# A change to a kernel

A Trainium2 kernel in Tile. Each change is traced through the code before it is run; then its result is given, and at the end why.

## The inputs

From the reference program:

~~~python
D_MODEL = 1024
BATCH = 1
SEQ = 512
DEPTH = 1
D_BRANCH = 512
N_BRANCHES = 3
EPS = 1e-6
GMLP_CHUNK = 128
GMLP_GROUPS = 4
GMLP_GDIM = D_BRANCH // GMLP_GROUPS
GLA_HEADS = 4
GLA_DK = D_BRANCH // 2 // GLA_HEADS
GLA_DV = D_BRANCH // GLA_HEADS
GLA_GATE_RANK = 16
GLA_GATE_TAU = 16.0
GLA_CHUNK = 64
DSA_HEADS = 4
DSA_HDIM = D_BRANCH // DSA_HEADS
DSA_IDX_HEADS = 4
DSA_IDX_DIM = 64
DSA_QBLOCK = 128
DSA_TOPK_MAX = 256
N_BUCKETS = 32
MAX_DISTANCE = 128
N_GROUPS = 4
EXPERTS_PER_GROUP = 4
N_EXPERTS = N_GROUPS * EXPERTS_PER_GROUP
D_EXPERT = 256
TOPK_IN_GROUP = 2
IN_SIZES = (
    D_BRANCH, D_BRANCH,
    GLA_HEADS * GLA_DK, GLA_HEADS * GLA_DK,
    GLA_HEADS * GLA_DV, GLA_HEADS * GLA_DV,
    GLA_GATE_RANK,
    DSA_HEADS * DSA_HDIM, DSA_HEADS * DSA_HDIM, DSA_HEADS * DSA_HDIM,
    DSA_IDX_HEADS * DSA_IDX_DIM, DSA_IDX_DIM, DSA_IDX_HEADS,
    N_BRANCHES * D_MODEL,
)
N_IN = sum(IN_SIZES)
N_META = 16
BLOCK_Q = 128
META_PAD = BLOCK_Q - N_META
def setup_inputs(seed=0):
    out = dict(first_inputs(seed))
    for name, value in second_inputs(seed + 1).items():
        if name != "x":
            out[name + "_2"] = value
    return out
def setup_inputs(seed=0):
    import zlib
    import numpy as np
    out = dict(_drawn_inputs(seed))
    spreads = {}
    factors = {'gmlp_ln_g': 4.503,
     'gmlp_ln_b': 22.964,
     'gmlp_b_s': 2.959,
     'gla_b_gate': 6.052,
     'gla_norm_g': 3.163,
     'dsa_qnorm_g': 8.0,
     'dsa_knorm_g': 8.0,
     'b_branch_gate': 4.775,
     'b_group': 51.369,
     'b_router': 44.499,
     'b_forget_2': 4.888,
     'g_ffn2_post_2': 3.684,
     'rel_bias': 4.629}
    for name, (base, spread) in spreads.items():
        noise = np.random.default_rng([zlib.crc32(name.encode()), seed]).standard_normal(out[name].shape)
        drawn = base * np.exp(spread * noise) if base else spread * noise
        out[name] = __import__('jax').numpy.asarray(drawn.astype(out[name].dtype))
    for name, factor in factors.items():
        out[name] = (out[name] * factor).astype(out[name].dtype)
    return out
~~~

## The kernel

This version passes the check below. Parts that the changes do not touch are left out, as marked.

~~~python
import math
from contextlib import ExitStack
import numpy as np
import concourse.bass as bass
import concourse.tile as tile
from concourse import mybir
from concourse._compat import with_exitstack
import concourse._compat as _compat
def _quiet(msg, *args, **kwargs):
    pass
_compat.warn_once_per_call_stack = _quiet
try:
    _compat.log.warn_once_per_call_stack = _quiet
    bass.log.warn_once_per_call_stack = _quiet
except Exception:
    pass
F32 = mybir.dt.float32
F32R = mybir.dt.float32r
I32 = mybir.dt.int32
AF = mybir.ActivationFunctionType
OP = mybir.AluOpType
AX = mybir.AxisListType
S = 512
D = 1024
KT = 8
EPS = 1e-6
NMETA = 16
L2 = S + NMETA
FF = 2816
FT = FF // 128
VEC = {}
def _vec_layout():
    pos = 0
    for name, n in (
        ("c", 8), ("b_mod", 48), ("g_norm1", 8), ("g_norm2", 8), ("gla_norm_g", 1),
        ("dsa_qnorm_g", 1), ("dsa_knorm_g", 1), ("b_branch_gate", 24),
        ("g_ffn1_pre_2", 8), ("g_ffn1_post_2", 8), ("g_mix_pre_2", 8), ("g_mix_post_2", 8),
        ("g_ffn2_pre_2", 8), ("g_ffn2_post_2", 8), ("conv_w_2", 12),
    ):
        VEC[name] = (pos, n)
        pos += n
    return pos
NVEC = _vec_layout()
def _fm(w):
    k, n = w.shape
    return w.reshape(k // 128, 128, n // 128, 128).transpose(2, 1, 0, 3).reshape(n // 128, 128, k)
def _tm(w):
    k = w.shape[0]
    return w.reshape(k // 256, 2, 128, 512).transpose(0, 2, 1, 3).reshape(k // 256, 128, 1024)
def _t5_buckets(n):
    d = np.arange(n)
    large = 16 + (np.log(np.maximum(d, 16).astype(np.float32) / np.float32(16))
                  / np.float32(math.log(8.0)) * np.float32(16)).astype(np.int32)
    return np.where(d < 16, d, np.minimum(large, 31))
# ... lines 55 to 109 left out
        w = f[f"w_ffn{i}_in_2"][0].reshape(8, 128, 2, FT, 128)
        o[f"wf{i}"] = np.ascontiguousarray(w.transpose(3, 2, 1, 0, 4).reshape(2 * FT, 128, 1024))
        w = f[f"w_ffn{i}_out_2"][0]
        o[f"wo{i}"] = np.ascontiguousarray(
            w.reshape(FT, 128, 8, 128).transpose(2, 1, 0, 3).reshape(8, 128, FF))
    q, k, v, fg, cb, cc, ci, ga, gc = np.split(
        f["w_in_2"][0], np.cumsum([512, 512, 512, 8, 512, 512, 512, 1024]).tolist(), axis=1)
    fp = np.zeros((D, 128), np.float32)
    fp[:, :8] = fg
    parts = [_fm(fp), _fm(q), _fm(k), _tm(v)]
    cc, ci, cb = _fm(cc), _fm(ci), _fm(cb)
    for j in range(4):
        parts += [cc[j:j + 1], ci[j:j + 1], cb[j:j + 1]]
    for b, g in ((f["w_conv_branch_2"][0], gc), (f["w_attn_branch_2"][0], ga)):
        b = b.reshape(4, 128, 4, 2, 128).transpose(2, 1, 3, 0, 4).reshape(4, 128, 1024)
        g = _fm(g)
        for j in range(4):
            parts.append(b[j:j + 1])
            parts.append(g[2 * j:2 * j + 2])
    parts.append(_fm(f["w_out_2"][0]))
    o["wb"] = np.concatenate(parts, 0)
    o["meta"] = np.ascontiguousarray(f["meta_tokens_2"].T.reshape(8, 128, NMETA).transpose(1, 0, 2))
    o["b_forget"] = f["b_forget_2"].reshape(8, 1)
    o["cm"], o["lv"] = _consts()
    return o
def _consts():
    cm = np.zeros((128, 4, 128), np.float32)
    p = np.arange(128)
    cm[p, 0, p] = 1.0
    cm[p, 1, 127 - p] = 1.0
    cm[:, 2, :] = (p[None, :] >= p[:, None])
    cm[:, 3, :] = np.where(p[None, :] <= p[:, None], 0.0, -1e30)
    lv = np.zeros((128, 8, 128), np.float32)
    for i in range(7):
        h = 64 >> i
        s, t = p[:, None] // h, p[None, :] // h
        lv[:, i, :] = ((s % 2 == 0) & (t == s + 1))
    lv[p, 7, p] = 1
    return cm, lv
AHEAD = 250
BEHIND = 600
FETCH = 600
SPLIT = 100
NEG = -3.0e38
TAKEN = -3.4e38
@with_exitstack
def kernel_body(ctx: ExitStack, tc: tile.TileContext, A, out, dbg=None):
    nc = tc.nc
    ve, sc, te, gp, sy = nc.vector, nc.scalar, nc.tensor, nc.gpsimd, nc.sync
    cst = ctx.enter_context(tc.tile_pool(name="cst", bufs=1))
    wst = ctx.enter_context(tc.tile_pool(name="wst", bufs=3))
    psp = ctx.enter_context(tc.tile_pool(name="psp", bufs=4, space=bass.MemoryType.PSUM))
    drp = ctx.enter_context(tc.tile_pool(name="drp", bufs=1, space=bass.MemoryType.DRAM))
    def acc():
        return psp.tile([128, 512], F32, tag="acc", name="acc")
    def aux():
        return psp.tile([128, 512], F32, tag="aux", name="aux", bufs=3)
    def dump(name, ap):
        if dbg is not None and name in dbg:
            sy.dma_start(dbg[name], ap)
    vec = cst.tile([128, NVEC + 5], F32, name="vec")
    sy.dma_start(vec, A["vec"])
    def V(name, i=0, n=1):
        p = VEC[name][0]
        return vec[:, p + i:p + i + n]
    cm = cst.tile([128, 4, 128], F32, name="cm")
    sy.dma_start(cm, A["cm"])
    ident, anti, upper, caus = (cm[:, i, :] for i in range(4))
    io4 = vec[:, NVEC:NVEC + 4]
    slot = vec[:, NVEC + 4:NVEC + 5]
    ones_d = cst.tile([128, 1], F32, name="ones_d")
    ve.memset(ones_d, 1.0 / D)
    ones_h = cst.tile([128, 1], F32, name="ones_h")
    ve.memset(ones_h, 1.0 / 128)
    ones_1 = cst.tile([128, 128], F32, name="ones_1")
    ve.memset(ones_1, 1.0)
    background = []
    def wload(src, n=1024):
        for _ in range(2):
            if background:
                background.pop(0)()
        with tc.high_priority(offset=AHEAD):
            raw = wst.tile([128, 1024], F32, tag="raw", name="raw", bufs=4)
            sy.dma_start(raw[:, :n], src)
            hi = wst.tile([128, 1024], F32R, tag="whi", name="whi")
            sc.activation(hi[:, :n], raw[:, :n], AF.Copy)
            lo = wst.tile([128, 1024], F32R, tag="wlo", name="wlo")
            ve.tensor_tensor(lo[:, :n], raw[:, :n], hi[:, :n].bitcast(F32), OP.subtract)
        return hi, lo
    def split(hi, lo, src):
        sc.activation(hi, src, AF.Copy)
        ve.tensor_tensor(lo, src, hi.bitcast(F32), OP.subtract)
    def mm3(ps, wh, wl, xh, xl, first, last):
        te.matmul(ps, wh, xh, start=first, stop=False)
        te.matmul(ps, wh, xl, start=False, stop=False)
        te.matmul(ps, wl, xh, start=False, stop=last)
    def lin_fm(src, xh, xl, k0=0, kt=KT):
        wh, wl = wload(src)
        ps = acc()
        for k in range(kt):
            c = slice((k0 + k) * 128, (k0 + k + 1) * 128)
            mm3(ps, wh[:, c], wl[:, c], xh[:, k, :], xl[:, k, :], k == 0, k == kt - 1)
        return ps
    def lin_tm(srcs, xh, xl):
        pss = [acc() for _ in range(4)]
        n = 2 * len(srcs)
        for i, src in enumerate(srcs):
            wh, wl = wload(src)
            for j in range(2):
                k = 2 * i + j
                c = slice(j * 512, (j + 1) * 512)
                for t in range(4):
                    r = slice(t * 128, (t + 1) * 128)
                    te.matmul(pss[t], xh[:, k, r], wh[:, c], start=k == 0, stop=False)
                    te.matmul(pss[t], xl[:, k, r], wh[:, c], start=False, stop=False)
                    te.matmul(pss[t], xh[:, k, r], wl[:, c], start=False, stop=k == n - 1)
        return pss
    wa = A["wa"]
    wpos = [0]
    def wnext(n=1, arr=None):
        arr = wa if arr is None else arr
        p = wpos[0]
        wpos[0] += n
        return arr[p] if n == 1 else [arr[p + i] for i in range(n)]
    res = ctx.enter_context(tc.tile_pool(name="res", bufs=1))
    wk = ctx.enter_context(tc.tile_pool(name="wk", bufs=4))
    b1x = ExitStack()
    b1 = b1x.enter_context(tc.tile_pool(name="b1", bufs=1))
    def rtile(name):
        return res.tile([128, KT, L2], F32, name=name, tag="x")[:, :, NMETA:]
    def w(n=512):
        return wk.tile([128, L2], F32, tag="w", name="w")[:, :n]
    def wd(n=512):
        return wk.tile([128, L2], F32, tag="wd", name="wd", bufs=4)[:, :n]
    def small(n, tag, bufs=2):
        return wk.tile([128, n], F32, tag=tag, name=tag, bufs=bufs)
    def s8(name, dt=F32):
        return b1.tile([128, 4, 512], dt, tag="s8", name=name, bufs=10)
    cact = cst.tile([128, 8], F32, name="cact")
# ... lines 249 to 251 left out
    mod = cst.tile([128, 48], F32, name="mod")
    def modulation(macc, i):
        for k in range(8):
            raw = wst.tile([128, 1024], F32, tag="raw", name="raw", bufs=4)
            sy.dma_start(raw, A["wmod"][i, k])
            if k == 0:
                ve.tensor_scalar(macc, raw, cact[:, k:k + 1], None, OP.mult)
            else:
                ve.scalar_tensor_tensor(macc, raw, cact[:, k:k + 1], macc, OP.mult, OP.add)
        ps = aux()
        for j in range(8):
            te.matmul(ps[:, j:j + 1], macc[:, j * 128:(j + 1) * 128], ones_1[:, 0:1], start=True, stop=True)
        ve.tensor_tensor(mod[:, i * 8:(i + 1) * 8], ps[:, :8], V("b_mod", i * 8, 8), OP.add)
    xt = rtile("xt")
    sy.dma_start(xt, A["xT"])
    def rsqrt_cols(dst, st, n, eps=EPS):
        x = small(16, "rq_x")[:, :n]
        t = small(16, "rq_t")[:, :n]
        ve.tensor_scalar(x, st, eps, None, OP.add)
        ve.tensor_scalar(t.bitcast(I32), x.bitcast(I32), 1, None, OP.logical_shift_right)
        ve.tensor_scalar(dst.bitcast(I32), t.bitcast(I32), -1.0, float(0x5F3759DF), OP.mult, OP.add)
        for _ in range(3):
            ve.tensor_tensor(t, dst, dst, OP.mult)
            ve.scalar_tensor_tensor(t, t, -0.5, x, OP.mult, OP.mult)
            ve.scalar_tensor_tensor(dst, t, 1.5, dst, OP.add, OP.mult)
    def sq_sum(st, src, col, first, last, w=w):
        sq = w()
        sc.activation(sq, src, AF.Square)
        for t in range(4):
            te.matmul(st[:, t:t + 1], sq[:, t * 128:(t + 1) * 128], col, start=first and t == 0,
                      stop=last and t == 3)
    def spread(cols, w=w):
        dg = w()
        for t in range(4):
            ve.tensor_scalar(dg[:, t * 128:(t + 1) * 128], ident, cols[:, t:t + 1], None, OP.mult)
        ps = aux()
        te.matmul(ps, ones_1, dg, start=True, stop=True)
        return ps
    def stat():
        return psp.tile([128, 16], F32, tag="st", name="st", bufs=1)
    hh = b1.tile([128, KT, S], F32R, name="hh", tag="hh")
    hl = b1.tile([128, KT, S], F32R, name="hl", tag="hl")
    def mod_norm(xt, hh, hl, g, sh, scl, each=None):
# ... lines 295 to 300 left out
        av = cst.tile([128, 8], F32, name="av" + g)
# ... lines 302 to 309 left out
    for i in (1, 0):
        modulation(b1.tile([128, 1024], F32, tag="t4a", name="macc"), i)
# ... lines 312 to 319 left out
    iw = b1.tile([128, 4, 4], F32, name="iw")
    pw = aux()
    for t in range(4):
        te.matmul(pw[:, t * 4:t * 4 + 4], misc[96:100, t * 128:(t + 1) * 128], ident[96:100, 96:100],
                  start=True, stop=True)
    ve.tensor_copy(iw, pw[:, :16].rearrange("p (a b) -> p a b", a=4))
    gw2 = wd(256)
# ... lines 327 to 329 left out
    lgate = b1.tile([128, 4, 256], F32, tag="t4b", name="lgate")
    for t in range(4):
        pz = aux()
        te.matmul(pz[:, :256], misc[64:80, t * 128:(t + 1) * 128], gw2[64:80, :], start=True, stop=True)
        ve.tensor_tensor(lgate[:, t, :], pz[:, :256], gbg, OP.add)
    rb = cst.tile([32, 4], F32, name="rb")
# ... lines 336 to 338 left out
    pl = aux()
    te.matmul(pl[0:4, :384], rb, bkt[0:32, 0:384], start=True, stop=True)
    line = w()
    ve.tensor_copy(line[0:4, 0:384], pl[0:4, :384])
    linedr = drp.tile([4, 384], F32, name="linedr")
    sy.dma_start(linedr, line[0:4, 0:384])
    dtp = b1.tile([128, 4, 256], F32, tag="t4a", name="dtp")
    for h in range(4):
# ... lines 347 to 349 left out
        pd = aux()
        te.matmul(pd[:, :256], anti, hank[:, 0:256], start=True, stop=True)
        ve.tensor_copy(dtp[:, h, :], pd[:, :256])
    masks = [caus]
    for i in range(1, 4):
        n = (i + 1) * 128
        score = b1.tile([128, 512], F32, tag="mk", name="score", bufs=3)
        for h in range(4):
            b = 64 * (h % 2)
            pr = aux()
            te.matmul(pr[:, :n], iq[b:b + 64, h // 2, i * 128:n], ik[b:b + 64, :n], start=True, stop=True)
            r = wd()
            sc.activation(r[:, :n], pr[:, :n], AF.Relu)
            if h == 0:
                ve.tensor_scalar(score[:, :n], r[:, :n], iw[:, i, h:h + 1], None, OP.mult)
            else:
                ve.scalar_tensor_tensor(score[:, :n], r[:, :n], iw[:, i, h:h + 1], score[:, :n],
                                        OP.mult, OP.add)
        gp.affine_select(out=score[:, i * 128:n], in_=score[:, i * 128:n], compare_op=OP.is_ge,
                         fill=NEG, base=0, pattern=[[-1, 128]], channel_multiplier=1)
        m8 = small(8, "m8")
        with tc.high_priority(offset=-BEHIND):
            for _ in range(16):
                ve.max(out=m8, in_=score[:, :n])
# ... lines 374 to 395 left out
    for i in range(4):
        n = (i + 1) * 128
        py = psp.tile([128, 512], F32, tag="st", name="py", bufs=1)
        for h in range(4):
            pl = aux()
            te.matmul(pl[:, :n], q8[:, h, i * 128:n], k8[:, h, :n], start=True, stop=True)
            lg = wd()
            ve.scalar_tensor_tensor(lg[:, :n], pl[:, :n], 128 ** -0.5, masks[i][:, :n], OP.mult, OP.add)
            a = max(n - 256, 0)
            ve.tensor_tensor(lg[:, a:n], lg[:, a:n], dtp[:, h, 256 - (n - a):], OP.add)
            mx = small(1, "mx")
            ve.tensor_reduce(mx, lg[:, :n], AX.X, OP.max, negate=True)
            sm = small(1, "sm")
            sc.activation(lg[:, :n], lg[:, :n], AF.Exp, bias=mx, accum_out=sm)
# ... lines 410 to 421 left out
    def bg_piece(i, n, k):
        raw, macc = bg[:, k % 3, :], bg[:, 3, :]
        sy.dma_start(raw, A["wmod"][i, k][:, n * 512:(n + 1) * 512])
        if k == 0:
            ve.tensor_scalar(macc, raw, cact[:, k:k + 1], None, OP.mult)
        else:
            ve.scalar_tensor_tensor(macc, raw, cact[:, k:k + 1], macc, OP.mult, OP.add)
        if k == 7:
            ps = aux()
            for j in range(4):
                te.matmul(ps[:, j:j + 1], macc[:, j * 128:(j + 1) * 128], ones_1[:, 0:1], start=True, stop=True)
            m = i * 8 + n * 4
            ve.tensor_tensor(mod[:, m:m + 4], ps[:, :4], V("b_mod", m, 4), OP.add)
    for i in (2, 4, 3, 5):
        for n in range(2):
            for k in range(8):
                background.append(lambda i=i, n=n, k=k: bg_piece(i, n, k))
    def gelu2(dst, ps):
        t = w()
        sc.activation(t, ps, AF.Square)
        ve.tensor_scalar(t, t, 0.044715, 1.0, OP.mult, OP.add)
        ve.tensor_tensor(t, t, ps, OP.mult)
        sc.activation(t, t, AF.Tanh, scale=math.sqrt(2.0 / math.pi))
        ve.scalar_tensor_tensor(dst, t, 1.0, ps, OP.add, OP.mult)
# ... lines 446 to 454 left out
    rc = small(16, "rc")
    rsqrt_cols(rc[:, 0:4], mv.rearrange("p (t two) -> p t two", two=2)[:, :, 1], 4, 4 * EPS)
    gl = s8("gl")
    sy.dma_start(gl[:, 0, :], A["gmlp_ln"][0:1, :].to_broadcast([128, 512]))
# ... lines 459 to 469 left out
    for g in range(4):
        ps = aux()
        for c in range(4):
            te.matmul(ps[:, c * 128:(c + 1) * 128], uv[:, 4 + c, g * 128:(g + 1) * 128],
                      gl[:, 3, g * 128:(g + 1) * 128], start=True, stop=True)
        y = w()
        ve.tensor_tensor(y.rearrange("p (c t) -> p c t", c=4), ps.rearrange("p (c t) -> p c t", c=4),
# ... lines 477 to 479 left out
    lv = cst.tile([128, 8, 128], mybir.dt.uint8, name="lv")
    lvf = wst.tile([128, 1024], F32, tag="raw", name="lvf", bufs=4)
# ... lines 482 to 484 left out
    for i in range(4):
        ps = lin_fm(wnext(), hh, hl)
        sc.activation(gqk[:, i, :], ps, AF.Copy, scale=0.125 if i < 2 else 1.0)
    sr = s8("sr")
    for i in range(4):
# ... lines 490 to 496 left out
    bbh = cst.tile([128, 24], F32, name="bbh")
    ve.tensor_scalar(bbh, V("b_branch_gate", 0, 24), 0.5, None, OP.mult)
    merged = rtile("merged")
    def branch(n, yh, yl, fin=None):
        for j in range(4):
            bh, bl = wload(wnext())
            for i in range(2):
# ... lines 504 to 506 left out
                sc.activation(th, pg, AF.Tanh, bias=bbh[:, n * 8 + m:n * 8 + m + 1], scale=0.5)
                pu = acc()
                for k in range(4):
                    c = slice((i * 4 + k) * 128, (i * 4 + k + 1) * 128)
                    mm3(pu, bh[:, c], bl[:, c], yh[:, k, :], yl[:, k, :], k == 0, k == 3)
                if n == 0:
                    ve.scalar_tensor_tensor(merged[:, m, :], th, 1.0, pu, OP.add, OP.mult)
                else:
                    ve.scalar_tensor_tensor(th, th, 1.0, pu, OP.add, OP.mult)
                    ve.tensor_tensor(merged[:, m, :], merged[:, m, :], th, OP.add)
# ... lines 517 to 527 left out
    for ti in range(2):
        ps = aux()
        for c in range(4):
            te.matmul(ps[:, c * 128:(c + 1) * 128], lgate[:, c, ti * 128:(ti + 1) * 128], upper,
                      start=True, stop=True)
        sc.activation(bcum[:, ti, :], ps, AF.Copy)
    T16 = 1.0 / 16
    kt = b1.tile([128, 4, 256], F32, tag="t4b", name="kt")
    eb = b1.tile([128, 2, 4], F32, name="eb")
    am = s8("am")
    gp.memset(am, 0.0)
    for ti in range(2):
# ... lines 540 to 555 left out
        for lev in range(8):
            if lev < 7:
                h = 64 >> lev
                z = wd()
                z4, b4, q4, k4 = (t.rearrange("p (n two h) -> p n two h", two=2, h=h) for t in (z, b, q, k))
                mid = b4[:, :, 0, h - 1:h].to_broadcast([128, 256 // h, h])
                ve.tensor_tensor(z4[:, :, 0, :], mid, b4[:, :, 0, :], OP.subtract)
# ... lines 563 to 566 left out
                zk = zq = z
            else:
                zk, zq = k, q
            for hd in range(2):
                r = slice(64 * hd, 64 * hd + 64)
                ps = aux()
                for c in range(4):
                    cc = slice(c * 128, (c + 1) * 128)
                    te.matmul(ps[:, cc], zk[r, cc], zq[r, cc], start=True, stop=True)
                ve.copy_predicated(am[:, 2 * ti + hd, :].rearrange("p (c t) -> p c t", c=4),
                                   lv[:, lev, None, :].to_broadcast([128, 4, 128]),
                                   ps.rearrange("p (c t) -> p c t", c=4))
    states = [None]
    for c in range(3):
        ps = aux()
        for hd in range(4):
            te.matmul(ps[64 * (hd % 2):64 * (hd % 2) + 64, (hd // 2) * 128:(hd // 2 + 1) * 128],
                      kt[:, c, hd * 64:(hd + 1) * 64], gv[:, c, hd * 128:(hd + 1) * 128],
                      start=True, stop=True)
        sn = b1.tile([128, 2, 128], F32, name="state", tag="state", bufs=3)
        if c == 0:
            ve.tensor_copy(sn, ps[:, :256].rearrange("p (a d) -> p a d", a=2))
        else:
            for ti in range(2):
                ve.scalar_tensor_tensor(sn[:, ti, :], states[c][:, ti, :], eb[:, ti, c:c + 1],
# ... lines 592 to 594 left out
    gng = cst.tile([128, 1], F32, name="gng")
    ve.tensor_scalar(gng, V("gla_norm_g"), 0.5, None, OP.mult)
    for hd in range(4):
        ps = aux()
        r = slice(64 * (hd % 2), 64 * (hd % 2) + 64)
        for c in range(4):
            cc = slice(c * 128, (c + 1) * 128)
            te.matmul(ps[:, cc], gv[:, c, hd * 128:(hd + 1) * 128], am[:, hd, cc], start=True, stop=c == 0)
            if c:
                te.matmul(ps[:, cc], states[c][r, hd // 2, :], qh[r, hd // 2, cc], start=False, stop=True)
        st = stat()
        sq_sum(st, ps, ones_h, True, True, wd)
        o = wd()
        ve.scalar_tensor_tensor(o, ps, gng, sr[:, hd, :], OP.mult, OP.mult)
# ... lines 609 to 622 left out
    SLOTS = 640 + 256
    disp = drp.tile([SLOTS, 1028], F32, name="disp")
    outr = drp.tile([SLOTS, 1024], F32, name="outr")
    mox = ExitStack()
    mo = mox.enter_context(tc.tile_pool(name="mo", bufs=1))
    def big(name, dt=F32R):
        return mo.tile([128, 4, 1024], dt, tag="big", name=name, bufs=4)
    def hrow():
        return mo.tile([128, 1028], F32, tag="ht", name="ht", bufs=2)
    def mt(name, *shape):
        return mo.tile([128, *shape], F32, name=name)
# ... lines 634 to 637 left out
    hres = res.tile([128, KT, L2], F32, name="hres", tag="x")
# ... lines 639 to 646 left out
    before = mt("before", 128)
    ve.tensor_tensor(before, upper, ident, OP.subtract)
    a2 = cst.tile([128, 8], F32, name="a2")
# ... lines 650 to 655 left out
    hall = mo.tile([128, 4, 1028], F32, name="hall")
    prt = psp.tile([128, 96], F32, tag="st", name="prt", bufs=1)
    tot = w()
    for m in range(KT):
# ... lines 660 to 663 left out
        if m == 0:
            sc.activation(tot, xm, AF.Square)
        else:
            sc.activation(sq, xm, AF.Square)
            if m < KT - 1:
                ve.tensor_tensor(tot, tot, sq, OP.add)
        for t in range(4):
            te.matmul(prt[:, t * 20:t * 20 + 20], xm[:, t * 128:(t + 1) * 128], wra[:, m, :],
                      start=m == 0 and t == 0, stop=False)
        for s_, f in ((tot, m == KT - 2), (sq, m == KT - 1)):
            for t in range(4 if f else 0):
                te.matmul(prt[:, 80 + t:81 + t], s_[:, t * 128:(t + 1) * 128], ones_d, start=False,
                          stop=m == KT - 1 and t == 3)
        pt = aux()
        for t in range(4):
# ... lines 679 to 711 left out
        return m
    goh = mt("goh", 4, 4)
    gm = first_of(lg[:, :, 0:4], goh, "g", 4)
    pp = aux()
    gflat = goh.rearrange("p t g -> p (t g)")
    te.matmul(pp[:, 0:16], ones_1, gflat, start=True, stop=True)
    te.matmul(pp[:, 16:32], before, gflat, start=True, stop=True)
    cp = mt("cp", 8, 4)
    ve.tensor_copy(cp, pp[:, 0:32].rearrange("p (t g) -> p t g", t=8))
    for t in range(1, 4):
        ve.tensor_tensor(cp[:, 4 + t, :], cp[:, 4 + t, :], cp[:, t - 1, :], OP.add)
        ve.tensor_tensor(cp[:, t, :], cp[:, t, :], cp[:, t - 1, :], OP.add)
    cnt, pos = cp[:, 3, :], cp[:, 4:8, :]
    moh, t4 = mt("moh", 4), mt("t4", 4)
    def dot4(dst, a, b):
        ve.tensor_tensor(t4, a, b, OP.mult)
        ve.tensor_reduce(dst, t4, AX.X, OP.add)
    b44 = lambda v: v[:, None, :].to_broadcast([128, 4, 4])
    key, km = mt("key", 4), mt("km", 1)
    ve.scalar_tensor_tensor(key, cnt, 4.0, io4, OP.mult, OP.subtract)
    ve.tensor_reduce(km, key, AX.X, OP.max)
    ve.tensor_scalar(moh, key, km, None, OP.is_equal)
    gidx = mt("gidx", 1)
    dot4(gidx, moh, io4)
    tabi = mo.tile([128, 8], I32, name="tabi")
    tab0 = mo.tile([128, 1], I32, name="tab0")
    ve.tensor_scalar(tab0, gidx, 24.0, None, OP.mult)
    gmm, pid = mt("gmm", 4, 4), mt("pid", 4)
    ve.tensor_tensor(gmm, goh, b44(moh), OP.mult)
    ve.scalar_tensor_tensor(gmm, pos, -4096.0, gmm, OP.add, OP.mult)
    ve.tensor_reduce(pid, gmm, AX.X, OP.add)
    ptk = [wd(256).bitcast(F32R) for _ in range(4)]
    for t in range(4):
        ve.tensor_scalar(ptk[t], io, pid[:, t:t + 1], None, OP.is_equal)
    rcb = w()
    for t in range(4):
        ve.tensor_scalar(rcb[:, t * 128:(t + 1) * 128], ones_1, rc4[:, t:t + 1], None, OP.mult)
    WHY = "the index of a group times its pieces, from a one-hot row"
    SPE = [mybir.EngineType.SP]
    def group_of(ap):
        return nc.values_load(ap, engines=SPE, min_val=0, max_val=72, skip_runtime_bounds_check_because=WHY)
    xd = big("xd").rearrange("p (h a) (b s) -> p h (a b) s", h=2, b=4)
    rawa = big("rawa", F32)
    NROW = 3
    CYC = ["a0", "a1", "a2", "a3"] + ["raw"] * 4 + ["b0", "b1", "b2", "b3"] + ["row"] * NROW
    npc = [0]
    rawb = [None]
    def wraw(src):
        tag = CYC[npc[0] % len(CYC)]
        npc[0] += 1
        if tag == "raw":
            raw = wst.tile([128, 1024], F32, tag=tag, name="raw", bufs=4)
        elif tag == "row":
            raw = mo.tile([128, 1024], F32, tag=tag, name="raw", bufs=NROW)
        else:
            if rawb[0] is None and tag[0] == "b":
                rawb[0] = big("rawb", F32)
            raw = (rawa if tag[0] == "a" else rawb[0])[:, int(tag[1]), :]
        with tc.high_priority(offset=FETCH):
            sy.dma_start(raw, src)
        return raw
    def wsplit(raw):
        with tc.high_priority(offset=SPLIT):
            hi = wst.tile([128, 1024], F32R, tag="whi", name="whi")
            lo = wst.tile([128, 1024], F32R, tag="wlo", name="wlo")
            split(hi, lo, raw)
        return hi, lo
    def piece(g, e, i):
        return A["we"][bass.ds(g + (e * 6 + i), 1)].rearrange("o p c -> (o p) c")
    g0 = group_of(tab0[0:1, 0:1])
    early = [wraw(piece(g0, 0, i)) for i in range(4)]
    ps = aux()
    for t in range(4):
        te.matmul(ps[:, 0:256], rcb[:, t * 128:(t + 1) * 128], ptk[t].bitcast(F32), start=t == 0, stop=t == 3)
    rcrow = w(256)
    sc.activation(rcrow, ps[:, 0:256], AF.Copy)
    for k in range(KT):
        ps = acc()[:, 0:256]
        c = slice(k * 128, (k + 1) * 128)
        for t in range(4):
            te.matmul(ps, xth[:, t, c], ptk[t], start=t == 0, stop=False)
            te.matmul(ps, xtl[:, t, c], ptk[t], start=False, stop=t == 3)
        xn = w(256)
        ve.scalar_tensor_tensor(xn, ps, a2[:, k:k + 1], rcrow, OP.mult, OP.mult)
        sc.activation(xd[:, 0, k, :], xn, AF.Identity, bias=sh2[:, k:k + 1])
        ve.scalar_tensor_tensor(xd[:, 1, k, :], xn, sh2[:, k:k + 1], xd[:, 0, k, :].bitcast(F32), OP.add, OP.subtract)
    tab = mt("tab", 8)
# ... lines 799 to 830 left out
    ve.tensor_reduce(tab[:, 6:7], nov, AX.X, OP.add)
    ve.tensor_copy(tabi[:, 0:7], tab[:, 0:7])
    lt, df = mt("lt", 4, 4), mt("df", 4)
    ve.tensor_tensor(df, base, osl, OP.subtract)
# ... lines 835 to 841 left out
    plci = mo.tile([128, 4], I32, name="plci")
# ... lines 843 to 861 left out
    sc.activation(w2, w2, AF.Exp)
    ve.tensor_scalar(w1, w2, 1.0, None, OP.add)
    ve.reciprocal(w1, w1)
    ve.scalar_tensor_tensor(w1, w1, 0.5, pg, OP.mult, OP.mult)
    ve.tensor_tensor(w2, w2, w1, OP.mult)
    ve.tensor_tensor(o1, o1, w1.to_broadcast([128, 4, 4]), OP.mult)
    ve.tensor_tensor(o2, o2, w2.to_broadcast([128, 4, 4]), OP.mult)
    ve.tensor_tensor(o1, o1, o2, OP.add)
    rows = [mo.tile([128, 1024], F32, tag="row", name=n, bufs=NROW) for n in ("ra2", "rsh2")]
    for cols, r in zip((a2, sh2), rows):
        for n in range(2):
            sc.activation(r[:, n * 512:(n + 1) * 512], spread(cols[:, n * 4:n * 4 + 4]), AF.Copy)
    sct = []
    ve.tensor_copy(hall[:, :, 1024:1028], o1)
    for t in range(4):
        h = hall[:, t, 0:1024]
        ve.scalar_tensor_tensor(h, h, rc4[:, t:t + 1], rows[0], OP.mult, OP.mult)
        ve.tensor_tensor(h, h, rows[1], OP.add)
        sct.append(gp.indirect_dma_start(
            out=disp, out_offset=bass.IndirectOffsetOnAxis(ap=plci[:, t:t + 1], axis=0),
            in_=hall[:, t, :], in_offset=None))
        for u in range(t):
            tc.declare_no_dep(sct[t].ins, sct[u].ins, reason="places are distinct")
    pcb = aux()
    for s in range(2):
        for t in range(4):
            te.matmul(pcb[:, s * 4:s * 4 + 4], ptk[t][:, s * 128:(s + 1) * 128].bitcast(F32), o1[:, t, :],
                      start=t == 0, stop=t == 3)
    cb0 = mt("cb0", 2, 4)
    ve.tensor_copy(cb0, pcb[:, 0:8].rearrange("p (s e) -> p s e", s=2))
    def load_tile(r0):
        xj = hrow()
        gp.dma_start(xj, disp[r0:r0 + 128, :])
        cb = mo.tile([128, 4], F32, tag="cb", name="cb", bufs=3)
        ve.tensor_copy(cb, xj[:, 1024:1028])
        xx = mo.tile([128, 2, KT, 128], F32R, tag="xx", name="xx", bufs=2)
        xh, xl = xx[:, 0], xx[:, 1]
        for n in range(2):
            pt = aux()
            for j in range(4):
                te.transpose(pt[:, j * 128:(j + 1) * 128], xj[:, n * 512 + j * 128:n * 512 + (j + 1) * 128], ident)
            split(xh[:, 4 * n:4 * n + 4, :], xl[:, 4 * n:4 * n + 4, :], pt.rearrange("p (k t) -> p k t", k=4))
        return xh, xl, cb
    def gate_up(raws, tiles, e):
        banks = [aux() for _ in tiles]
        for i, raw in enumerate(raws):
            wh, wl = wsplit(raw() if callable(raw) else raw)
            for j in range(2):
                k = 2 * i + j
                c = slice(j * 512, (j + 1) * 512)
                for ps, (xh, xl, _) in zip(banks, tiles):
                    te.matmul(ps, xh[:, k, :], wh[:, c], start=k == 0, stop=False)
                    te.matmul(ps, xl[:, k, :], wh[:, c], start=False, stop=False)
                    te.matmul(ps, xh[:, k, :], wl[:, c], start=False, stop=k == 7)
        acts = []
        for ps, (_, _, cb) in zip(banks, tiles):
            a = w(256)
            sc.activation(a, ps[:, 0:256], AF.Tanh, scale=0.5)
            ve.scalar_tensor_tensor(a, a, 1.0, ps[:, 0:256], OP.add, OP.mult)
            ve.scalar_tensor_tensor(a, a, cb[:, e:e + 1], ps[:, 256:512], OP.mult, OP.mult)
            acts.append(a)
        return acts
    def down(raws, acts, outs, e):
        parts = []
        for a in acts:
            pt = psp.tile([128, 256], F32, tag="st", name="pat", bufs=1)
            for j in range(2):
                te.transpose(pt[:, j * 128:(j + 1) * 128], a[:, j * 128:(j + 1) * 128], ident)
            ah = mo.tile([128, 2, 128], F32R, tag="ah", name="eah", bufs=2)
            al = mo.tile([128, 2, 128], F32R, tag="al", name="eal", bufs=2)
            split(ah, al, pt.rearrange("p (k t) -> p k t", k=2))
            parts.append((ah, al))
        for k, raw in enumerate(raws):
            wh, wl = wsplit(raw())
            for (ah, al), po in zip(parts, outs):
                for n in range(2):
                    c = slice(n * 512, (n + 1) * 512)
                    f, l = e == 0 and k == 0, e == 3 and k == 1
                    te.matmul(po[n], ah[:, k, :], wh[:, c], start=f, stop=False)
                    te.matmul(po[n], al[:, k, :], wh[:, c], start=False, stop=False)
                    te.matmul(po[n], ah[:, k, :], wl[:, c], start=False, stop=l)
    def store(po, r0):
        ot = hrow()
        for n in range(2):
            sc.activation(ot[:, n * 512:(n + 1) * 512], po[n], AF.Copy)
        sc.dma_start(outr[r0:r0 + 128, :], ot[:, 0:1024])
    def further(j):
        g = group_of(tabi[0:1, 4 + j:5 + j])
        t = load_tile(640 + 128 * j)
        po = [acc(), acc()]
        def rw(e, i):
            raw = wst.tile([128, 1024], F32, tag="raw", name="raw", bufs=4)
            sy.dma_start(raw, piece(g, e, i))
            return raw
        for e in range(4):
            acts = gate_up([lambda i=i: rw(e, i) for i in range(4)], [t], e)
            down([lambda i=i: rw(e, 4 + i) for i in range(2)], acts, [po], e)
        store(po, 640 + 128 * j)
    nover = nc.values_load(tabi[0:1, 6:7], min_val=0, max_val=2,
                           skip_runtime_bounds_check_because="at most two tiles can remain")
    with tc.If(nover > 0):
        further(0)
        with tc.If(nover > 1):
            further(1)
    gs = [g0, None, None, None]
    tiles = [[(xd[:, 0, :, s * 128:(s + 1) * 128], xd[:, 1, :, s * 128:(s + 1) * 128], cb0[:, s, :])
              for s in range(2)], None, None, None]
    outs = [None] * 4
    pend = None
    yts = []
    for p in range(4):
        for e in range(4):
            if e == 0 and p:
                gs[p] = group_of(tabi[0:1, p:p + 1])
            raws = early if p == e == 0 else [lambda i=i: wraw(piece(gs[p], e, i)) for i in range(4)]
            acts = gate_up(raws, tiles[p], e)
            if pend:
                pend()
            if e == 1 and p < 3:
                tiles[p + 1] = [load_tile(256 + 128 * p)]
            def pend(p=p, e=e, acts=acts):
                if e == 0:
                    outs[p] = [[acc(), acc()] for _ in tiles[p]]
                down([lambda i=i: wraw(piece(gs[p], e, 4 + i)) for i in range(2)], acts, outs[p], e)
                if e == 3 and p < 3:
                    for j, po in enumerate(outs[p]):
                        store(po, 128 * j if p == 0 else 128 + 128 * p)
            if p == 3 and e == 1:
                for t in range(4):
                    yts.append(hall[:, t, :])
                    gp.indirect_dma_start(out=hall[:, t, 0:1024], out_offset=None, in_=outr,
                                          in_offset=bass.IndirectOffsetOnAxis(ap=plci[:, t:t + 1], axis=0))
                plast = wd().bitcast(F32R)
                ve.tensor_scalar(plast, spread(plc), slot, None, OP.is_equal)
    banks = {}
    def back(k):
        ps = banks[k] = acc() if k < 2 else aux()
        for t in range(4):
            te.matmul(ps[:, t * 128:(t + 1) * 128], yts[t][:, k * 128:(k + 1) * 128], ident,
                      start=t == 0, stop=False)
    for k in range(5):
        back(k)
    pend()
    xx = mo.tile([128, 2, 1024], F32R, tag="xx", name="oo", bufs=2)
    oh, ol = xx[:, 0], xx[:, 1]
    for n in range(2):
        c = slice(n * 512, (n + 1) * 512)
        split(oh[:, c], ol[:, c], outs[3][0][n])
    def x2(k):
        if k not in banks:
            back(k)
        ps, c = banks[k], slice(k * 128, (k + 1) * 128)
        te.matmul(ps, oh[:, c], plast, start=False, stop=False)
        te.matmul(ps, ol[:, c], plast, start=False, stop=True)
        ve.scalar_tensor_tensor(x1[:, k, :], ps, mod[:, 40 + k:41 + k], x1[:, k, :], OP.mult, OP.add)
    for k in range(KT):
        x2(k)
    mox.close()
    dump("x2", x1)
    toks = [(16, 144), (144, 272), (272, 400), (400, 528), (0, 16)]
    def halves(n):
        return [(0, 264), (264, 528)] if n == L2 else [(0, n)]
    def lin2(outs, xh, xl, n, m=128):
        hs = halves(n)
        pss = [[acc() for _ in hs] for _ in outs]
        nk = sum(k for _, k in outs[0])
        k0 = 0
# ... lines 1029 to 1039 left out
    def sq2(tot, src, k):
        if k == 0:
            sc.activation(tot, src, AF.Square)
        else:
            sq = w(tot.shape[1])
            sc.activation(sq, src, AF.Square)
            ve.tensor_tensor(tot, tot, sq, OP.add)
    def rstd2(tot, n, eps=EPS):
        st = stat()
        ts = toks if n == L2 else [(a - 16, b - 16) for a, b in toks[:4]]
        for t, (a, b) in enumerate(ts):
            a2_ = min(a, n - 128)
# ... lines 1052 to 1059 left out
        for a, b in halves(n):
            ps = aux()
            te.matmul(ps[:, 0:b - a], ones_1, dg[:, a:b], start=True, stop=True)
            out.append((ps, (a, b)))
        return rc, out
    def pre_norm(h, g, uh, ul, n, pool):
        tot = w(n)
        for k in range(KT):
            sc.activation(uh[:, k, :], h[:, k, :], AF.Copy, scale=V(g, k))
            ve.scalar_tensor_tensor(ul[:, k, :], h[:, k, :], V(g, k), uh[:, k, :].bitcast(F32), OP.mult, OP.subtract)
            sq2(tot, h[:, k, :], k)
        rc, rs = rstd2(tot, n)
        row = pool.tile([128, n], F32, name="rsrow", tag="rsrow")
        for ps, (a, b) in rs:
            sc.activation(row[:, a:b], ps[:, 0:b - a], AF.Copy)
        return rc, row
    def post_norm(h, y, tot, g, n, eps):
        _, rs = rstd2(tot, n, eps)
        for k in range(KT):
            t = w(n)
            for ps, (a, b) in rs:
                ve.scalar_tensor_tensor(t[:, a:b], y[:, k, a:b], g[:, k:k + 1], ps[:, 0:b - a], OP.mult, OP.mult)
            ve.tensor_tensor(h[:, k, :], h[:, k, :], t, OP.add)
    def ffn(i, h, n):
        gh = cst.tile([128, 8], F32, name=f"gh{i}")
        ve.tensor_scalar(gh, V(f"g_ffn{i}_post_2", 0, 8), 0.5, None, OP.mult)
        with tc.tile_pool(name=f"ffn{i}", bufs=1) as fp:
            uh = fp.tile([128, KT, n], F32R, name="uh")
            ul = fp.tile([128, KT, n], F32R, name="ul")
            _, rs = pre_norm(h, f"g_ffn{i}_pre_2", uh, ul, n, fp)
            ah = fp.tile([128, FT, n], F32R, name="fah")
            al = fp.tile([128, FT, n], F32R, name="fal")
            for j in range(FT):
                wf = A[f"wf{i}"]
                if j == 0:
                    pa, pb = lin2([[(wf[2 * j], 8)], [(wf[2 * j + 1], 8)]], uh, ul, n)
                else:
                    (pa,) = lin2([[(wf[2 * j], 8)]], uh, ul, n)
                t, t2 = w(n), w(n)
# ... lines 1099 to 1108 left out
            y = fp.tile([128, KT, n], F32, name="fy", tag="uh")
# ... lines 1110 to 1121 left out
    with tc.tile_pool(name="at", bufs=1) as at:
        uh = at.tile([128, KT, L2], F32R, name="auh", tag="uh")
        ul = at.tile([128, KT, L2], F32R, name="aul", tag="ul")
        rc, rs = pre_norm(hres, "g_mix_pre_2", uh, ul, L2, at)
        rr = rs[:, NMETA:]
        def wb1():
            return [(wnext(1, wb), 8)]
        rh, rl = uh[:, :, NMETA:], ul[:, :, NMETA:]
        bf = cst.tile([8, 1], F32, name="bf")
# ... lines 1131 to 1142 left out
        nF = at.tile([8, L2], F32, name="nF")
        ve.tensor_tensor_scan(nF, one8[0:8], fn_[0:8], 0.0, OP.mult, OP.add)
        q8 = at.tile([128, 4, S], F32, name="aq")
# ... lines 1146 to 1148 left out
        k8 = at.tile([128, 4, L2], F32, name="ak")
# ... lines 1150 to 1153 left out
        v8 = at.tile([128, 5, 512], F32, name="av8")
        pss = [acc() for _ in range(4)] + [aux()]
        for i, src in enumerate(wnext(4, wb)):
            wh, wl = wload(src)
            for j in range(2):
                k = 2 * i + j
                c = slice(j * 512, (j + 1) * 512)
                for ps, (a, b) in zip(pss, toks):
                    o = ps[0:b - a, :]
                    te.matmul(o, uh[:, k, a:b], wh[:, c], start=k == 0, stop=False)
                    te.matmul(o, ul[:, k, a:b], wh[:, c], start=False, stop=False)
                    te.matmul(o, uh[:, k, a:b], wl[:, c], start=False, stop=k == 7)
        for t, (ps, (a, b)) in enumerate(zip(pss, toks)):
            sc.activation(v8[0:b - a, t, :], ps[0:b - a, :], AF.Copy, scale=rc[0:b - a, t:t + 1])
        yh = at.tile([128, 4, S], F32R, name="yah2")
        yl = at.tile([128, 4, S], F32R, name="yal2")
        for h in range(8):
            r = slice(64 * (h % 2), 64 * (h % 2) + 64)
            se = at.tile([8, 128], F32, name="se2", tag="se2", bufs=2)
            ve.tensor_copy(se, ident[0:8, h:h + 1].to_broadcast([8, 128]))
            fr = at.tile([128, L2], F32, name="fr", tag="fr", bufs=2)
            for a, b in ((0, 264), (264, 528)):
                ps = aux()
                te.matmul(ps[:, 0:264], se, nF[:, a:b], start=True, stop=True)
                sc.activation(fr[:, a:b], ps[:, 0:264], AF.Copy)
            py = psp.tile([128, 512], F32, tag="st", name="py", bufs=1)
            for i in range(4):
                n = NMETA + (i + 1) * 128
                qi = q8[r, h // 2, i * 128:(i + 1) * 128]
                lg = wd(L2)
                for a, b in ([(0, n)] if n <= 512 else [(0, 264), (264, 528)]):
                    ps = aux()
                    te.matmul(ps[:, 0:b - a], qi, k8[r, h // 2, a:b], start=True, stop=True)
                    ve.scalar_tensor_tensor(lg[:, a:b], ps[:, 0:b - a], 0.125, fr[:, a:b], OP.mult, OP.add)
                ve.tensor_tensor(lg[:, n - 128:n], lg[:, n - 128:n], caus, OP.add)
                mx = small(1, "mx")
                ve.tensor_reduce(mx, lg[:, :n], AX.X, OP.max, negate=True)
                sm = small(1, "sm")
                sc.activation(lg[:, :n], lg[:, :n], AF.Exp, bias=mx, accum_out=sm)
# ... lines 1193 to 1201 left out
                ptm = at.tile([16, 128], F32, name="ptm", tag="ptm", bufs=2)
                ve.tensor_copy(ptm, pm[0:16, 0:128])
                o = py[r, i * 128:(i + 1) * 128]
                vc = slice(h * 64, (h + 1) * 64)
                te.matmul(o, v8[0:16, 4, vc], ptm, start=True, stop=False)
                for j in range(i + 1):
                    te.matmul(o, v8[:, j, vc], pts[:, j * 128:(j + 1) * 128], start=False, stop=j == i)
            split(yh[r, h // 2, :], yl[r, h // 2, :], py[r, :])
        dump("yattn", yh.bitcast(F32))
        ch = at.tile([128, 4, S], F32R, name="ych2")
        cl = at.tile([128, 4, S], F32R, name="ycl2")
# ... lines 1213 to 1227 left out
        mg = at.tile([128, KT, S], F32, name="mg2", tag="mg")
        for n, (xh, xl) in enumerate(((ch, cl), (yh, yl))):
            for j in range(4):
                bh, bl = wload(wnext(1, wb))
                for i in range(2):
# ... lines 1233 to 1236 left out
                    sc.activation(th, th, AF.Tanh, scale=0.5)
                    pu = acc()
                    for k in range(4):
                        c = slice((i * 4 + k) * 128, (i * 4 + k + 1) * 128)
                        mm3(pu, bh[:, c], bl[:, c], xh[:, k, :], xl[:, k, :], k == 0, k == 3)
                    if n == 0:
                        ve.scalar_tensor_tensor(mg[:, m, :], th, 1.0, pu, OP.add, OP.mult)
                    else:
                        ve.scalar_tensor_tensor(th, th, 1.0, pu, OP.add, OP.mult)
                        ve.tensor_tensor(mg[:, m, :], mg[:, m, :], th, OP.add)
        mh = at.tile([128, KT, S], F32R, name="mh2", tag="uh")
        ml = at.tile([128, KT, S], F32R, name="ml2", tag="ul")
        for k in range(KT):
            split(mh[:, k, :], ml[:, k, :], mg[:, k, :])
        y = at.tile([128, KT, S], F32, name="my2", tag="mg")
# ... lines 1252 to 1260 left out
def kernel(**inputs):
    import concourse.bacc as bacc
    from concourse.bass_utils import run_bass_kernel_spmd
    arrays = _prep(inputs)
    nc = bacc.Bacc("TRN2", target_bir_lowering=False, num_devices=1)
    feeds, aps = {}, {}
    for name, a in arrays.items():
        a = np.ascontiguousarray(a)
        feeds[f"in_{name}_dram"] = a
        aps[name] = nc.dram_tensor(f"in_{name}_dram", a.shape, mybir.dt.from_np(a.dtype),
                                   kind="ExternalInput").ap()
    out = nc.dram_tensor("out_0_dram", (128, KT, S), F32, kind="ExternalOutput").ap()
    with tile.TileContext(nc) as tc:
        kernel_body(tc, aps, out)
    r = run_bass_kernel_spmd(nc, [feeds], core_ids=[0])
# ... lines 1276 to 1278 left out
~~~

## The check

Each version is built for the chip and then run in the instruction-level simulator with its race detector on. The run must end, and the outputs must be finite and agree with the reference within bounds. A version can fail by a data race, a semaphore race, a deadlock, NaN or inf, wrong values, a read of memory that it has not written, or a refusal by the build. The simulator fills memory that was never written with NaN and refuses most reads of bytes that still belong to an earlier tile. Tile gives a tile its slot at its first write; tiles of one tag take their slots in the order in which the code first writes them, while other ready work may be reordered; a deadlock over slots is found when the kernel is built.

## Change 1, to the kernel above

~~~diff
--- before.py
+++ after.py
@@ -150,6 +150,7 @@
 BEHIND = 600
 FETCH = 600
 SPLIT = 100
+WHEN = (0, 2)
 NEG = -3.0e38
 TAKEN = -3.4e38
 @with_exitstack
@@ -957,12 +958,6 @@
             acts = gate_up([lambda i=i: rw(e, i) for i in range(4)], [t], e)
             down([lambda i=i: rw(e, 4 + i) for i in range(2)], acts, [po], e)
         store(po, 640 + 128 * j)
-    nover = nc.values_load(tabi[0:1, 6:7], min_val=0, max_val=2,
-                           skip_runtime_bounds_check_because="at most two tiles can remain")
-    with tc.If(nover > 0):
-        further(0)
-        with tc.If(nover > 1):
-            further(1)
     gs = [g0, None, None, None]
     tiles = [[(xd[:, 0, :, s * 128:(s + 1) * 128], xd[:, 1, :, s * 128:(s + 1) * 128], cb0[:, s, :])
               for s in range(2)], None, None, None]
@@ -971,13 +966,20 @@
     yts = []
     for p in range(4):
         for e in range(4):
+            if (p, e) == WHEN:
+                nover = nc.values_load(tabi[0:1, 6:7], min_val=0, max_val=2,
+                                       skip_runtime_bounds_check_because="at most two tiles can remain")
+                with tc.If(nover > 0):
+                    further(0)
+                    with tc.If(nover > 1):
+                        further(1)
             if e == 0 and p:
                 gs[p] = group_of(tabi[0:1, p:p + 1])
             raws = early if p == e == 0 else [lambda i=i: wraw(piece(gs[p], e, i)) for i in range(4)]
             acts = gate_up(raws, tiles[p], e)
             if pend:
                 pend()
-            if e == 1 and p < 3:
+            if e == 2 and p < 3:
                 tiles[p + 1] = [load_tile(256 + 128 * p)]
             def pend(p=p, e=e, acts=acts):
                 if e == 0:
~~~

### Trace

1. Hunks in diff order.
- Hunk 1 adds `WHEN = (0, 2)`, a host constant.
- Hunk 2 removes the `nover` load and the two nested `tc.If` blocks with `further(0)` and `further(1)` from before the main expert loop. They touch tags `ht`, `cb`, `xx`, `raw`, `whi`, `wlo`, `aux`, `st`, `w`, `ah`, `al`, `acc` and DRAM `disp`, `outr`.
- Hunk 3 puts the same block at the head of the iteration where `(p, e) == WHEN`.
- Hunk 4 moves the load of `tiles[p + 1]` from `e == 1` to `e == 2` (tags `ht`, `cb`, `xx`, `aux`).

2. Names. `WHEN` is module level. `nover` reads `tabi[0:1, 6:7]`, written by `ve.tensor_copy(tabi[:, 0:7], tab[:, 0:7])` long before either position. `further` is defined above the loop. Rows 640.. of `disp` are written by the four indirect scatters, also earlier. No read comes before its writer.

3. Hunk 4: does each tile arrive before its use? `tiles[1]` is now made in iteration (0,2) and first used by `gate_up` at (1,0); `tiles[3]` is made at (2,2) and used at (3,0). `xx` has 2 slots. Made in order: two by `further`, then `tiles[1]`, `tiles[2]` at (1,2), `tiles[3]` at (2,2), then `oo`. `tiles[3]` needs the slot of `tiles[1]`, last read by `gate_up(1,3)`, which precedes (2,2). `oo` needs the slot of `tiles[2]`, last read at (2,3). `cb` has 3 slots: `cb` of `tiles[1]` is last read in `gate_up(1,3)`. `ht` has 2 slots, and each `hrow` ends with its transposes or its store. Hunk 4 closes: one iteration later is still before every use.

4. Hunk 3, DRAM. `further(0)` and `further(1)` store rows 640 to 895 of `outr`; the gather `in_=outr` is at (3,1), after both. The main stores write rows 0..255 for p = 0, then 256.. and 384.. for p = 1, 2. The ranges are disjoint, and the gather follows all of them in code order, so Tile's tracked dependencies order it.

5. Hunk 3, weight buffers. At (0,2) the pieces fetched through `wraw` number as follows: `early` takes 0..3 (`a0..a3`), `gate_up(0,1)` takes 4..7 (four `raw` tiles), and down(0,0) takes 8 and 9 (`b0`, `b1`). The four `raw` tiles are last read by the `wsplit` calls of `gate_up(0,1)`, before the block. `further` then takes `raw` slots in turn, each freed after its own split. This tag is free to proceed.

6. Hunk 3, tag `w` (4 slots). Pending at (0,2) is the closure for (0,1), holding its `acts`: two `w` tiles. `further` has one act per expert, read by its own `down` in the same loop trip. Two held plus one or two in turn fits in 4.

7. Hunk 3, tags `aux` and `st`. Banks of `gate_up(0,1)` are last read by the two act instructions on them, traced before the block; the `pat` tile of down(0,0) is done with its split. Both are free.

8. Hunk 3, tag `acc`. PSUM holds `acc` 4 slots, `aux` 3, `st` 1: 8 banks of 2 KiB, which is all of them, as the Trainium skill's PSUM page counts 8 per partition. Run the loop:
- (0,0): `gate_up` over 2 tiles; `pend` is None, so nothing runs; closure (0,0) is set.
- (0,1): `gate_up`; then `pend()` runs closure (0,0): `outs[p] = [[acc(), acc()] for _ in tiles[p]]` with two tiles, so 4 `acc` tiles. `down(..., outs[0], 0)` writes all four with `start=f` true. All 4 slots are taken.
- (0,2): the moved block runs before `gate_up` and before closure (0,1).

9. Question: are the four banks finished by then? Closures (0,1), (0,2) and (0,3) still add to `outs[0]`; `stop=l` needs `e == 3 and k == 1`. They are read last by `store(po, 128 * j ...)` in closure (0,3), which runs in iteration (1,0). So at the block the four tiles are open accumulations, and their releases depend on instructions traced after the block.

10. `further(0)` does `po = [acc(), acc()]`, and `down(..., [po], 0)` makes their first write. That write needs a slot of tag `acc`; with four of four held, it waits for the release of `outs[0]`.

11. Question: could the scheduler hoist the remaining work on `outs[0]` above the block? Closure (0,1) calls `down`, which first-writes `pat` (tag `st`, one slot), `ah`, `al`, `whi` and `wlo`. `further(0)` first-writes tiles of these same tags earlier in the code, and tiles of a tag are first written in code order. So the `pat` of closure (0,1) must follow the `pat` tiles of `further`, those of experts 1 to 3 included, which come after the first writes of `po`. `gate_up(0,2)`, needed for closure (0,2), similarly needs `aux` after the `aux` tiles of `further`. The `If` is also scheduled as one unit, with nothing from outside interleaved. The hoist is ruled out.

12. The cycle: first write of `po` → release of `outs[0]` → store in closure (0,3) → down(0,1) to down(0,3) → `pat`, `whi` and `aux` slots queued behind those of `further` → completion of the `If` body → first write of `po`. The run-time value of `nover` does not matter, since both branches are traced and allocated at build time.

13. The old position for comparison: before the loop, `outs[0]` did not exist, the `acc` banks of the `xd` computation had been read out, and `store(po, ...)` inside `further` ended each pair. Only position (0,2) or later within p = 0 meets four open banks; (0,1) would have come before closure (0,0).

14. Other suspicions: `tc.If` inside a Python loop is fine, as the loop unrolls and `WHEN` matches once. The register for `gs[0]` is `g0`, loaded earlier. No new operand or shape appears.

15. Weighing: the moved load and the DRAM ranges close. The slot cycle on `acc` is certain on every schedule and is found while the kernel is built, before any value exists. Forecast: a deadlock over slots.

Verdict before the run: it deadlocks (chance of passing: 3 in 100).

### Result

The version deadlocked.

~~~text
DeadlockException: Deadlock detected!
Tile w_5274 (needed by I-5200, BassTileConditionalBlock from kernel.py::972) is waiting for a slot of tag 'w' (without tag= or offset=, a tile's tag is its name) of pool 'wk' (bufs=4); only 2 of that tag's slots are held (by w_5132, w_5136), but this control-flow block can't start until as many are free as its body uses.
If the tiles on a line above must be live at the same time, raise bufs= for their tag or give some of them another tag.
  line 1275, in kernel: with tile.TileContext(nc) as tc:
~~~

## Trying a fix

The message says that the block of line 972 waits for slots of `w`, of which w_5132 and w_5136 hold two of four. They fit the two `acts` of closure (0,1): its `pend()` is traced only after the block at `WHEN = (0, 2)`. Step 6 counted tiles in turn, but the block reserves all that its body uses before it starts; eight acts in four slots likely take all four. Even with `w` cured, step 8's four open `acc` tiles of `outs[0]` would block `po`. At (0,1) closure (0,0) has not run, so `acc` is free, but its two `acts` still hold `w`. The repair takes that position and acts off `w`. Tag `wd` is free there: `ptk` took all four slots and is last read for `cb0`.

~~~diff
--- before.py
+++ after.py
@@ -151,5 +151,5 @@
 FETCH = 600
 SPLIT = 100
-WHEN = (0, 2)
+WHEN = (0, 1)
 NEG = -3.0e38
 TAKEN = -3.4e38
@@ -904,5 +904,5 @@
             split(xh[:, 4 * n:4 * n + 4, :], xl[:, 4 * n:4 * n + 4, :], pt.rearrange("p (k t) -> p k t", k=4))
         return xh, xl, cb
-    def gate_up(raws, tiles, e):
+    def gate_up(raws, tiles, e, w=w):
         banks = [aux() for _ in tiles]
         for i, raw in enumerate(raws):
@@ -956,5 +956,5 @@
             return raw
         for e in range(4):
-            acts = gate_up([lambda i=i: rw(e, i) for i in range(4)], [t], e)
+            acts = gate_up([lambda i=i: rw(e, i) for i in range(4)], [t], e, wd)
             down([lambda i=i: rw(e, 4 + i) for i in range(2)], acts, [po], e)
         store(po, 640 + 128 * j)
~~~

The body then asks for no `w`, finds four free `wd` slots of the same width, and meets no open `acc` tile. Both `xx` slots are free because `tiles[1]` is still made at (0,2); the `aux` banks of (0,0) are read by its acts before the block. No tag grows, so the space totals stand. The remaining risk is a tile of a body tag held through a left-out line, or a dependency across the block; the old position makes both unlikely. Chance of passing: 86 in 100.

The patched version passed the check.

The run confirms the patched version for the check; it was not run on a chip. The two parts, `WHEN = (0, 1)` and `wd` for the acts of `further`, were not run apart, so it stays unproven that each is needed. The patch cures the fault and adds no slots; the acts of `further` now take `wd` slots after `ptk` and before `plast`, instead of slots of `w`. It gives up the block's place at (0,2), but the block stays in the loop and the later `load_tile` stays. That `wd` is free across the left-out lines was inferred. The reason given for the two free `xx` slots was wrong: the block stands at the head of (0,1), so `tiles[1]` would be made after it even with the old `e == 1`.

## Why change 1 failed

The deciding rule is in the message: a control-flow block waits until as many slots of a tag are free as its body uses. The rest is in the order of the code. Releasing the held `acts` needs closure (0,1), whose `down` first-writes tiles of `st`, `whi` and `wlo` behind those of the body. In the original position neither acts nor `outs[0]` existed yet.

On a chip. The build stops while the instructions are being ordered, so no program exists and nothing reaches a chip.

The trace in hindsight. The forecast of a deadlock was right, but the reported cause is not the one found: steps 8 to 12 rest on `acc`, the message on `w`. Steps 10 and 12 also place the wait at the first write of `po` inside the body, while by the message the block waits before it starts. Step 6 is false where it says "fits in 4". Step 13 is false: "Only position (0,2) or later within p = 0 meets four open banks". The head of (1,0) does too, since closure (0,3) runs after its `gate_up`. The `acc` cycle is likely a real second obstacle, not run alone; the patched version avoids it at (0,1), the place that step 13 rightly puts before closure (0,0). Step 11's remark that the `If` is scheduled as one unit was the useful fact.

To carry over. When a conditional block moves into a software-pipelined loop, list for each tag its body uses the tiles still pending there, and require the body's slots to be free all at once when it starts.
